# A change to a kernel

A Trainium2 kernel in Tile for eight cores. Each change is traced through the code before it is run; then its result is given, and at the end why.

## The inputs

From the reference program:

~~~python
D_MODEL = 1024
BATCH = 1
SEQ = 1024
DEPTH = 1
N_HEADS_DIFF = 8
HEAD_DIM_DIFF = 64
V_DIM_DIFF = 2 * HEAD_DIM_DIFF
Q_BLOCK = 128
N_HEADS_GLA = 4
KEY_DIM_GLA = D_MODEL // 2 // N_HEADS_GLA
VAL_DIM_GLA = D_MODEL // N_HEADS_GLA
GLA_RANK = 16
GLA_TAU = 16.0
GLA_CHUNK = 64
N_GROUPS = 4
EXPERTS_PER_GROUP = 8
N_EXPERTS = N_GROUPS * EXPERTS_PER_GROUP
TOP_K_IN_GROUP = 2
D_EXPERT = D_MODEL // 2
MOE_BLOCK = 128
LN_EPS = 1e-5
DEEPNORM_ALPHA = (2.0 * DEPTH) ** 0.25
DEEPNORM_BETA = (8.0 * DEPTH) ** -0.25
W_QA = N_HEADS_DIFF * 2 * HEAD_DIM_DIFF
W_KA = N_HEADS_DIFF * 2 * HEAD_DIM_DIFF
W_VA = N_HEADS_DIFF * V_DIM_DIFF
W_QB = N_HEADS_GLA * KEY_DIM_GLA
W_KB = N_HEADS_GLA * KEY_DIM_GLA
W_VB = N_HEADS_GLA * VAL_DIM_GLA
W_GB = N_HEADS_GLA * VAL_DIM_GLA
W_AB = GLA_RANK
W_GATES = 2 * D_MODEL
IN_WIDTHS = (W_QA, W_KA, W_VA, W_QB, W_KB, W_VB, W_GB, W_AB, W_GATES)
D_IN = W_QA + W_KA + W_VA + W_QB + W_KB + W_VB + W_GB + W_AB + W_GATES
~~~

The reference program's inputs, by name, type and shape, before any split over the cores:

~~~text
x: bfloat16 [1, 1024, 1024]
c: bfloat16 [1, 1024]
w_ada: bfloat16 [1, 1024, 6144]
b_ada: bfloat16 [1, 6144]
w_in: bfloat16 [1, 1024, 8208]
b_gates: bfloat16 [1, 2048]
w_alpha: bfloat16 [1, 16, 512]
b_alpha: bfloat16 [1, 512]
lambda_q1: bfloat16 [1, 64]
lambda_k1: bfloat16 [1, 64]
lambda_q2: bfloat16 [1, 64]
lambda_k2: bfloat16 [1, 64]
diff_norm_g: bfloat16 [1, 128]
gla_norm_g: bfloat16 [1, 256]
w_branch_a: bfloat16 [1, 1024, 1024]
w_branch_b: bfloat16 [1, 1024, 1024]
w_out: bfloat16 [1, 1024, 1024]
ln1_g: bfloat16 [1, 1024]
ln1_b: bfloat16 [1, 1024]
w_router_g: bfloat16 [1, 1024, 4]
b_router_g: bfloat16 [1, 4]
w_router_e: bfloat16 [1, 1024, 32]
b_router_e: bfloat16 [1, 32]
w_gate_e: bfloat16 [1, 32, 1024, 512]
w_up_e: bfloat16 [1, 32, 1024, 512]
w_down_e: bfloat16 [1, 32, 512, 1024]
ln2_g: bfloat16 [1, 1024]
ln2_b: bfloat16 [1, 1024]
~~~

## The kernel

This version passes the check below. Parts that the changes do not touch are left out, as marked.

~~~python
from contextlib import ExitStack
from concourse import bass, mybir
from concourse.masks import make_identity
from concourse.kernels.custom_comms.mesh import (
    tile_mesh_allgather_device,
    tile_mesh_alltoall_device,
)
G8 = [list(range(8))]
W8 = ("core_a", "core_b", "hbm")
BF = mybir.dt.bfloat16
F16 = mybir.dt.float16
F32 = mybir.dt.float32
I32 = mybir.dt.int32
A = mybir.ActivationFunctionType
OP = mybir.AluOpType
AX = mybir.AxisListType
ET = mybir.EngineType
EPS = 1e-5
ALPHA = 2.0 ** 0.25
# ... lines 20 to 26 left out
def kernel(tc, ins, outs):
    nc = tc.nc
    V, S, P, T = nc.vector, nc.scalar, nc.gpsimd, nc.tensor
# ... lines 30 to 35 left out
    with es:
        dram = es.enter_context(tc.tile_pool(name="dram", bufs=1, space=bass.MemoryType.DRAM))
        cp = es.enter_context(tc.sbuf_pool(name="const", bufs=1))
        sp2 = es.enter_context(tc.sbuf_pool(name="small2", bufs=2))
        big = es.enter_context(tc.sbuf_pool(name="big", bufs=1))
        ps = es.enter_context(tc.psum_pool(name="ps", bufs=1))
        def B(off_kb, shape, dt, name):
            return big.tile(shape, dt, name=name, offset=int(off_kb * KB))
        def PS(bank, shape, dt, name):
            return ps.tile(shape, dt, name=name, offset=2 * KB * bank)
        mmc = [0]
        def mm(shape, dt=F32):
            mmc[0] ^= 1
            return PS(mmc[0], shape, dt, f"mm{mmc[0]}")
        x_sb = cp.tile([128, 1024], BF, name="x_sb")
# ... lines 51 to 66 left out
        ident = cp.tile([128, 128], BF, name="ident")
# ... lines 68 to 70 left out
        u_all = dram.tile([1024, 1024], BF, name="u_all")
        y_part = dram.tile([1024, 1024], BF, name="y_part")
# ... lines 73 to 78 left out
        V.tensor_copy(out=cf[:], in_=ccol[:])
        ce = cp.tile([128, 1], F32, name="ce")
        S.activation(ce[:], cf[:], A.Tanh, scale=0.5)
        V.tensor_scalar(out=ce[:], in0=ce[:], scalar1=0.5, scalar2=0.5, op0=OP.mult, op1=OP.add)
        cond = cp.tile([128, 1], BF, name="cond")
        V.tensor_tensor(out=cond[:], in0=cf[:], in1=ce[:], op=OP.mult)
        def ln_stats(src, tag):
# ... lines 86 to 88 left out
            mv = sp2.tile([128, 2], F32, name="lnmv")
            V.bn_aggr(out=mv[:], in_=st[:].rearrange("p a b -> p (a b)"))
            rs = sp2.tile([128, 1], F32, name="lnrs")
# ... lines 92 to 94 left out
        mv, rs = ln_stats(x_sb, "ln1")
        xh = B(126.5, [128, 1024], BF, "xh")
        V.tensor_scalar(out=xh[:], in0=x_sb[:], scalar1=mv[:, 0:1], scalar2=rs[:], op0=OP.subtract, op1=OP.mult)
# ... lines 98 to 107 left out
        V.tensor_copy(out=adap[:, 0:16], in_=ps_a[:, 0:16])
        adaR = B(181.75, [128, 8, 16], F32, "adaR")
        with tc.collective(replica_groups=G8, shared_outs=[adaR[:], u[:]], sems=2) as cc:
            s0, s1 = cc.sems
            cc.remote_dma_broadcast_einops(adaR[:], adap[:, 0:16], remote_sem=s0, repeat="R p f -> S p R f")
            cc.remote_dma_broadcast_einops(u[:].rearrange("p r k t -> p r (k t)"), xhT[:], remote_sem=s1, repeat="R p f -> S p R f")
# ... lines 114 to 117 left out
            cc.wait_inc(s0, 16, acquire=[adaR[:]])
            cc.wait_inc(s1, 16, acquire=[u[:]])
        for q in range(1, 3):
            nc.sync.dma_start(out=wada[:, 2048 * q:2048 * q + 2048], in_=ins["w_ada"][0, :, 2048 * q:2048 * q + 2048])
        for at, off in ((0, 2048), (128, 4096), (272, 5120)):
# ... lines 123 to 142 left out
        with tc.issue_after(sent.ins), tc.issue_after(xh_done.ins):
# ... lines 144 to 177 left out
            tri = cp.tile([128, 128], BF, name="tri")
# ... lines 179 to 183 left out
            ones = cp.tile([128, 128], BF, name="ones")
# ... lines 185 to 191 left out
        V.tensor_copy(out=badT[:], in_=ps_b[:])
        V.tensor_reduce(out=adaT[:, 0:16], in_=adaR[:].rearrange("p r j -> p j r"), axis=AX.X, op=OP.add)
        V.tensor_tensor(out=adaT[:, 0:16], in0=adaT[:, 0:16], in1=badT[:, 0:16], op=OP.add)
        V.tensor_scalar(out=sc1p[:], in0=adaT[:, 8:16], scalar1=1.0, scalar2=None, op0=OP.add)
        for hh in range(2):
# ... lines 197 to 202 left out
        wg = B(0, [128, 4, 8, 512], BF, "wg")
# ... lines 204 to 252 left out
        wu = B(80, [128, 4, 8, 512], BF, "wu")
        wd = B(112, [128, 4, 4, 1024], BF, "wd")
        P.tensor_scalar(out=ggr[:], in0=ggr[:], scalar1=0.5, scalar2=None, op0=OP.mult)
        live = {}
# ... lines 257 to 268 left out
        def half(hh):
            return slice(512 * hh, 512 * hh + 512)
        def mmt(bank, key, shape, dt=F32):
# ... lines 272 to 299 left out
        def _(b, sl):
            p_ = mmt(sl["mm"][0], ("tok", b), [128, 512])
            for k in range(8):
                T.matmul(p_[:, 0:400], lhsT=u[:, b, k, :], rhs=w_tok[:, k, :], start=(k == 0), stop=(k == 7))
        @family("tka")
        def _(b, sl):
            p_ = live["tok", b]
            S.copy(Vv[:, b, :], p_[:, 0:272])
            t = sp2.tile([128, 128], F32, name="tg")
            S.activation(t[:], p_[:, 272:400], A.Tanh, scale=0.5)
# ... lines 310 to 318 left out
        def _(sl):
            V.tensor_tensor(out=lprod[:, 0, :], in0=lamt[:, 0, :], in1=lamt[:, 1, :], op=OP.mult)
            V.tensor_tensor(out=lprod[:, 1, :], in0=lamt[:, 2, :], in1=lamt[:, 3, :], op=OP.mult)
            V.tensor_reduce(out=lsum[:], in_=lprod[:], axis=AX.X, op=OP.add)
        @task("sv2")
        def _(sl):
            S.activation(lsum[:], lsum[:], A.Exp)
        @task("sv3")
        def _(sl):
            V.tensor_tensor(out=nlam[:], in0=lsum[:, 1:2], in1=lsum[:, 0:1], op=OP.subtract)
# ... lines 329 to 333 left out
        def _(ic, sl):
            i, c = divmod(ic, 10)
            L = 128 * (i + 1)
            if c == 0:
                live["su", i] = sp2.tile([128, 2], F32, name="su")
            p_ = PS(2 + 2 * c, [128, 512 if i < 4 else 1024], F32, f"S{c}")
            nh = (L + 511) // 512
            for hh in range(nh):
                e = min(L, 512 * hh + 512)
                last = hh == nh - 1
                T.matmul(p_[:, 512 * hh:e], lhsT=qA[c][:, 128 * i:128 * i + 128], rhs=kA[c][:, 512 * hh:e], start=True, stop=not last)
                if last:
                    T.matmul(p_[:, L - 128:L], lhsT=ident[:], rhs=cmask[:], start=False, stop=True)
            live["S", ic] = p_
        @family("M")
        def _(ic, sl):
            L = 128 * (ic // 10 + 1)
            nm = sp2.tile([128, 1], F32, name=f"nm{ic % 10}")
            V.tensor_reduce(out=nm[:], in_=live["S", ic][:, 0:L], axis=AX.X, op=OP.max, negate=True)
            live["nm", ic] = nm
        @family("E")
        def _(ic, sl):
# ... lines 356 to 361 left out
            S.activation(pt[:, 0:L], live.pop(("S", ic))[:, 0:L], A.Exp, bias=live.pop(("nm", ic))[:], accum_out=live["su", i][:, c:c + 1])
            live["P", ic] = pt
        @family("BL")
        def _(i, sl):
            L = 128 * (i + 1)
            su = live["su", i]
            r = sp2.tile([128, 2], F32, name="r")
            V.reciprocal(out=r[:], in_=su[:])
            cn = sp2.tile([128, 1], F32, name="cn")
# ... lines 371 to 373 left out
            V.scalar_tensor_tensor(out=at[:, 0:L], in0=live.pop(("P", 10 * i + 1))[:, 0:L], scalar=cn[:], in1=live.pop(("P", 10 * i))[:, 0:L], op0=OP.mult, op1=OP.add)
            live["at", i], live["r", i] = at, r
        @family("LM")
        def _(i, sl):
            lim = sp2.tile([128, 2], F32, name="lim")
            P.tensor_tensor(out=lim[:], in0=big2[:], in1=live.pop(("su", i))[:, 0:1].to_broadcast([128, 2]), op=OP.mult)
            r2 = sp2.tile([128, 1], F32, name="r2")
# ... lines 381 to 383 left out
        def _(i, sl):
            pt_ = PS(6, [128, 1024], BF, "tp")
            at = live.pop(("at", i))
            for j in range(i + 1):
                T.transpose(pt_[:, 128 * j:128 * j + 128], at[:, 128 * j:128 * j + 128], ident[:])
            live["tp", i] = pt_
        @family("C")
        def _(i, sl):
# ... lines 392 to 394 left out
            S.copy(aT[:, 0:L], live.pop(("tp", i))[:, 0:L])
            live["aT", i] = aT
        @family("PV")
        def _(i, sl):
            po = PS(7, [128, 128], F32, "po")
            aT = live.pop(("aT", i))
            for j in range(i + 1):
                T.matmul(po[:], lhsT=aT[:, 128 * j:128 * j + 128], rhs=Vv[:, j, 0:128], start=(j == 0), stop=(j == i))
            live["po", i] = po
        @family("OC")
        def _(i, sl):
            lim = live.pop(("lim", i))
            oc = sp2.tile([128, 128], F32, name="oc")
# ... lines 408 to 410 left out
        def _(i, sl):
            jk = sp2.tile([128, 128], F32, name="jk")
            sq = sp2.tile([128, 4], F32, name="sq")
            S.activation(jk[:], live["oc", i][:], A.Square, scale=live["r2", i][:], accum_out=sq[:, 0:1])
            live["sq", i] = sq
        @family("PW")
        def _(i, sl):
# ... lines 418 to 420 left out
            P.tensor_scalar(out=sq[:, 2:3], in0=sq[:, 0:1], scalar1=3.4028235e38 * 2.0 ** -20, scalar2=live.pop(("r2", i))[:], op0=OP.is_lt, op1=OP.mult)
# ... lines 422 to 427 left out
        def _(sl):
            p_ = mmt(sl["mm"][0], "dt", [16, 1024], BF)
            for b in range(8):
                T.transpose(p_[:, 128 * b:128 * b + 128], Vv[:, b, 256:272], ident[:])
        @task("da")
        def _(sl):
            live["abT"] = B(174.75, [16, 1024], BF, "abT")
            S.copy(live["abT"][:], live.pop("dt")[:])
        @family("dl")
        def _(hh, sl):
            q_ = mmt(sl["mm"][0], ("dl", hh), [128, 512])
            T.matmul(q_[:], lhsT=walp[:], rhs=live["abT"][:, half(hh)], start=True, stop=True)
        @family("db")
        def _(hh, sl):
            S.activation(az[:, half(hh)], live["dl", hh][:], A.Abs, bias=balf[:])
        @family("dz")
        def _(hh, sl):
            S.activation(z[:, half(hh)], live.pop(("dl", hh))[:], A.Identity, bias=balf[:])
        @task("dlog")
        def _(sl):
            S.activation(az[:], az[:], A.Exp, scale=-1.0)
            S.activation(az[:], az[:], A.Ln, bias=1.0)
        @task("ds1")
        def _(sl):
            V.scalar_tensor_tensor(out=z[:], in0=z[:], scalar=0.0, in1=az[:], op0=OP.min, op1=OP.subtract)
        @task("ds2")
        def _(sl):
            V.tensor_tensor_scan(out=Gc[:].rearrange("p c t -> p (c t)"), data0=rst[:], data1=z[:], initial=0.0, op0=OP.mult, op1=OP.add)
        @task("ds3")
        def _(sl):
            V.tensor_tensor(out=D[:], in0=Gc[:], in1=Gc[:, :, 31:32].to_broadcast([128, 16, 64]), op=OP.subtract)
# ... lines 459 to 462 left out
        def _(sl):
            S.activation(az[:], D[:].rearrange("p c t -> p (c t)"), A.Exp, scale=-1.0 / 16)
        @task("de2")
        def _(sl):
            S.activation(Ac[:], Gc[:, :, 63], A.Exp, scale=1.0 / 16)
            S.activation(Bc[:], D[:, :, 63], A.Exp, scale=1.0 / 16)
            S.activation(Cc[:], Gc[:, :, 31], A.Exp, scale=1.0 / 16)
        @task("de3")
        def _(sl):
            S.activation(z[:], D[:].rearrange("p c t -> p (c t)"), A.Exp, scale=1.0 / 16)
        for j, (nm_, w_) in enumerate((("ga", w_ga), ("gb", w_gb))):
            fams[nm_] = lambda hh, sl, w_=w_, nm_=nm_: chunk(w_, nm_, hh, sl)
            fams[nm_ + "e"] = lambda hh, sl, j=j, nm_=nm_: S.activation(gT[:, 4 * hh:4 * hh + 4, j, :], live.pop((nm_, hh))[:].rearrange("p (b t) -> p b t", t=128), A.Tanh, scale=0.5, bias=bgn[:, j:j + 1])
# ... lines 476 to 478 left out
        def _(hh, sl):
            V.tensor_tensor(out=kd[:, half(hh)], in0=live.pop(("kb", hh))[:], in1=az[:, half(hh)], op=OP.mult)
        @family("qbe")
        def _(hh, sl):
            V.scalar_tensor_tensor(out=qd[:, half(hh)], in0=live.pop(("qb", hh))[:], scalar=128.0 ** -0.5, in1=z[:, half(hh)], op0=OP.mult, op1=OP.mult)
        @family("gf")
        def _(q, sl):
            p_ = mmt(sl["mm"][0], ("gf", q), [128, 512], BF)
            for jj in range(4):
                b = 4 * q + jj
                T.transpose(p_[:, 128 * jj:128 * jj + 128], kd[:, 128 * b:128 * b + 128], ident[:])
        @family("gc")
        def _(q, sl):
# ... lines 492 to 496 left out
            S.copy(live["kt"][:, half(q)], live.pop(("gf", q))[:])
        @family("gk")
        def _(q, sl):
            kt = live["kt"]
            for hh in range(2):
                p_ = mmt(sl["mm"][hh], ("gk", q, hh), [128, 4, 128])
                for jj in range(4):
                    b = 4 * q + jj
                    T.matmul(p_[:, jj, :], lhsT=kt[64 * hh:64 * hh + 64, 128 * b:128 * b + 128], rhs=Vv[64 * hh:64 * hh + 64, b, 128:256], start=True, stop=True)
        @family("gv")
        def _(q, sl):
            kvv = live["kvb"][:].rearrange("p (b two) v -> p two b v", two=2)
            Bcv = Bc[:].rearrange("p (b two) -> p two b", two=2)
            for hh in range(2):
                V.tensor_tensor(out=kvv[:, hh, 4 * q:4 * q + 4, :], in0=live.pop(("gk", q, hh))[:], in1=Bcv[:, hh, 4 * q:4 * q + 4].rearrange("p (c o) -> p c o", o=1).to_broadcast([128, 4, 128]), op=OP.mult)
# ... lines 512 to 520 left out
        def _(q, sl):
            lo, hi = ((0, 7), (7, 15))[q]
            n = hi - lo
            e = V if q else P
            e.tensor_tensor(out=live["cs"][:, lo:hi, :], in0=live["St"][:, lo:hi, :], in1=Cc[:, lo + 1:hi + 1].rearrange("p (c o) -> p c o", o=1).to_broadcast([128, n, 128]), op=OP.mult)
        @family("gi")
        def _(q, sl):
            p_ = mmt(sl["mm"][0], ("gi", q), [128, 4, 128])
            for jj in range(4):
                s_ = slice(128 * (4 * q + jj), 128 * (4 * q + jj) + 128)
                T.matmul(p_[:, jj, :], lhsT=kd[:, s_], rhs=qd[:, s_], start=True, stop=True)
        @family("gm")
        def _(q, sl):
            if "am" not in live:
                live["am"] = B(180.75, [128, 8, 128], BF, "am")
            V.tensor_tensor(out=live["am"][:, 4 * q:4 * q + 4, :], in0=live.pop(("gi", q))[:], in1=gmask[:].rearrange("p (o t) -> p o t", o=1).to_broadcast([128, 4, 128]), op=OP.mult)
        @family("go")
        def _(q, sl):
            cs = live["cs"]
            p_ = mmt(sl["mm"][0], ("go", q), [128, 4, 128])
            for jj in range(4):
                b = 4 * q + jj
                T.matmul(p_[:, jj, :], lhsT=live["am"][:, b, :], rhs=Vv[:, b, 128:256], start=True, stop=False, skip_group_check=True)
                for hh in range(2):
                    cix = 2 * b + hh
                    if cix > 0:
                        T.matmul(p_[64 * hh:64 * hh + 64, jj, :], lhsT=qd[:, 64 * cix:64 * cix + 64], rhs=cs[:, cix - 1, :], start=False, stop=True, skip_group_check=True)
        @family("gq")
        def _(q, sl):
            for jj in range(4):
                jk = sp2.tile([128, 128], F32, name="jk")
                S.activation(jk[:], live["go", q][:, jj, :], A.Square, accum_out=sssq[:, 4 * q + jj:4 * q + jj + 1])
# ... lines 553 to 556 left out
        def _(sl):
            sv_ = sssq[:].rearrange("p (b o) -> p b o", o=1)
            V.tensor_copy(out=SNDb[:, :, 128:129], in_=sv_)
            return V.tensor_tensor(out=SNDb[:, :, 129:130], in0=sv_, in1=SNDb[:, :, 128:129], op=OP.subtract)
# ... lines 561 to 571 left out
"""
        def ada_take():
            V.tensor_reduce(out=adaT[:, 16:48], in_=adaR2[:].rearrange("p r j -> p j r"), axis=AX.X, op=OP.add)
# ... lines 575 to 578 left out
            V.tensor_tensor(out=alo[:], in0=adaT[:, 16:48], in1=ahi[:], op=OP.subtract)
        res_slots = {"m": "mm", "P": "P", "a": "at", "A": "aT"}
        with tc.collective(replica_groups=G8, shared_outs=[gts[:], adaR2[:], RCV[:], RCVb[:]], sems=4) as cc:
            sg_, s2, s0, s1 = cc.sems
            @task("gts")
            def _(sl):
                cc.remote_dma_broadcast_einops(gts[:], gT[:].rearrange("p b j t -> p b (j t)"), remote_sem=sg_, rearrange="R P S F -> S P R F")
                cc.remote_dma_broadcast_einops(adaR2[:], adap[:, 16:48], remote_sem=s2, repeat="R p f -> S p R f")
            with tc.manual_schedule(engines={ET.PE, ET.Activation, ET.DVE}):
                ps_a2 = PS(7, [128, 48], F32, "po")
                for j in range(16, 48):
                    T.matmul(ps_a2[:, j:j + 1], lhsT=wada[:, 128 * j:128 * j + 128], rhs=cond[:], start=True, stop=True)
# ... lines 591 to 604 left out
            cc.remote_dma_broadcast_einops(RCV[:], SND[:], remote_sem=s0, rearrange="R P S F -> S P R F")
            cc.remote_dma_broadcast_einops(RCVb[:], SNDb[:], remote_sem=s1, rearrange="R P S F -> S P R F")
            for t in (wu, wd):
                for g in range(4):
                    tc.keep_in_program_order(P.memset(t[0:1, g, 0, 0:1], 0.0))
            cc.wait_inc(s2, 16, acquire=[adaR2[:]])
            cc.wait_inc(sg_, 16, acquire=[gts[:]])
            cc.wait_inc(s0, 16, acquire=[RCV[:]])
            cc.wait_inc(s1, 16, acquire=[RCVb[:]])
        rows = {}
        for j, nm in enumerate(["ln1_g", "ln1_b", "ln2_g", "ln2_b"]):
            t = B(144 + 2 * j, [128, 1024], BF, "row_" + nm)
            nc.sync.dma_start(out=t[:], in_=ins[nm][0].partition_broadcast(128))
            rows[nm] = t
        load_expert(wu, "w_up_e", 8)
        load_expert(wd, "w_down_e", 4)
        arow = [B(152 + 4 * q, [128, 1024], F32, f"arow{q}") for q in range(4)]
        g1row, sh2row, sc2row, g2row = arow
        def spread(q, banks):
            for half_, bank in enumerate(banks):
                p_ = PS(bank, [128, 512], F32, f"sp{bank}")
                for jj in range(4):
                    k = 8 * q + 4 * half_ + jj
                    T.matmul(p_[:, 128 * jj:128 * jj + 128], lhsT=ahi[:, k:k + 1].to_broadcast([128, 128]), rhs=ident[:], start=True, stop=False)
                    T.matmul(p_[:, 128 * jj:128 * jj + 128], lhsT=alo[:, k:k + 1].to_broadcast([128, 128]), rhs=ident[:], start=False, stop=True)
                S.copy(arow[q][:, half(half_)], p_[:])
# ... lines 631 to 640 left out
        lo_, hi_ = slice(0, cut), slice(cut, 1024)
        def branch(q, j, w, src):
            p_ = PS(2 + 2 * q + j, [128, 4, 128], F32, f"br{q}{j}")
            for jj in range(4):
                n = 4 * q + jj
                for k in range(8):
                    T.matmul(p_[:, jj, :], lhsT=w[:, k, 128 * n:128 * n + 128], rhs=src[:, k, :], start=(k == 0), stop=(k == 7))
            pab[q, j] = p_
        def stats(src, done):
            st = sp2.tile([128, 2, 6], F32, name="lnst")
            for hh in range(2):
                done(hh)
                V.bn_stats(out=st[:, hh, :], in_=src[:, half(hh)])
            mv = sp2.tile([128, 2], F32, name="lnmv")
            V.bn_aggr(out=mv[:], in_=st[:].rearrange("p a b -> p (a b)"))
            rs = sp2.tile([128, 2], F32, name="lnrs2")
            P.tensor_scalar(out=rs[:, 0:1], in0=mv[:, 1:2], scalar1=EPS, scalar2=None, op0=OP.add)
            P.tensor_tensor(out=rs[:, 0:1], in0=rs[:, 0:1], in1=neghalf[:, 0:1], op=OP.pow)
            P.tensor_scalar(out=rs[:, 1:2], in0=mv[:, 0:1], scalar1=rs[:, 0:1], scalar2=-1.0, op0=OP.mult, op1=OP.mult)
            return mv, rs
        def norm_affine(out, src, mv, rs, grow, brow, tmp):
            S.activation(tmp[:, hi_], src[:, hi_], A.Identity, scale=rs[:, 0:1], bias=rs[:, 1:2])
            P.tensor_tensor(out=tmp[:, hi_], in0=tmp[:, hi_], in1=grow[:, hi_], op=OP.mult)
            P.tensor_tensor(out=out[:, hi_], in0=tmp[:, hi_], in1=brow[:, hi_], op=OP.add)
            for c_ in (half(0), slice(512, cut)):
                V.scalar_tensor_tensor(out=tmp[:, c_], in0=src[:, c_], scalar=mv[:, 0:1], in1=grow[:, c_], op0=OP.subtract, op1=OP.mult)
                V.scalar_tensor_tensor(out=out[:, c_], in0=tmp[:, c_], scalar=rs[:, 0:1], in1=brow[:, c_], op0=OP.mult, op1=OP.add)
        with tc.manual_schedule(engines={ET.PE, ET.Activation, ET.DVE}):
            ada_take()
            spread(0, (0, 1))
            for hf in range(2):
                p_ = PS(6 + hf, [128, 512], BF, f"oat{hf}")
                for jj in range(4):
                    T.transpose(p_[:, 128 * jj:128 * jj + 128], RCV[:, 4 * hf + jj, 0:128], ident[:])
                o_ = oaT[:, 4 * hf:4 * hf + 4, :].rearrange("p k t -> p (k t)")
                if hf == 0:
                    S.copy(o_, p_[:])
# ... lines 678 to 682 left out
            V.tensor_reduce(out=rs4[:], in_=ssq8[:].rearrange("p (h two) -> p h two", two=2), axis=AX.X, op=OP.add)
            P.tensor_scalar(out=rs4[:], in0=rs4[:], scalar1=1.0 / 256, scalar2=EPS, op0=OP.mult, op1=OP.add)
            P.tensor_tensor(out=rs4[:], in0=rs4[:], in1=neghalf[:], op=OP.pow)
            for h in range(4):
                V.tensor_scalar(out=diag[:, h, :], in0=ident[:], scalar1=rs4[:, h:h + 1], scalar2=None, op0=OP.mult)
            for hf in range(2):
                p_ = PS(6 + hf, [128, 512], F32, f"obt{hf}")
                for jj in range(4):
                    k = 4 * hf + jj
                    T.matmul(p_[:, 128 * jj:128 * jj + 128], lhsT=RCVb[:, k, 0:128], rhs=diag[:, k // 2, :], start=True, stop=True)
                o_ = obT[:, 4 * hf:4 * hf + 4, :].rearrange("p k t -> p (k t)")
                if hf == 0:
                    S.copy(o_, p_[:])
                else:
                    V.tensor_copy(out=o_, in_=p_[:])
            for q in range(2):
                V.scalar_tensor_tensor(out=ta[q][:], in0=gts[:, 4 * q:4 * q + 4, 0:128], scalar=1.0, in1=pab[q, 0][:], op0=OP.add, op1=OP.mult)
            spread(1, (0, 1))
            branch(0, 1, wbb, obT)
            branch(1, 1, wbb, obT)
            for q in range(2):
                V.scalar_tensor_tensor(out=tb[q][:], in0=gts[:, 4 * q:4 * q + 4, 128:256], scalar=1.0, in1=pab[q, 1][:], op0=OP.add, op1=OP.mult)
                V.tensor_tensor(out=mixT[:, 4 * q:4 * q + 4, :], in0=ta[q][:], in1=tb[q][:], op=OP.add)
            spread(2, (6, 7))
            py = [PS(hh, [128, 512], F32, f"mm{hh}") for hh in range(2)]
            for kk, hh in ((0, 0), (0, 1), (4, 0), (4, 1)):
                for k in range(kk, kk + 4):
                    T.matmul(py[hh][:], lhsT=mixT[:, k, :], rhs=wo[:, k, half(hh)], start=(k == 0), stop=(k == 7))
            spread(3, (4, 5))
            h1 = B(178, [128, 1024], F32, "h1")
            def h1_half(hh):
                V.tensor_tensor(out=h1[:, half(hh)], in0=py[hh][:], in1=g1row[:, half(hh)], op=OP.mult)
                V.scalar_tensor_tensor(out=h1[:, half(hh)], in0=x_sb[:, half(hh)], scalar=ALPHA, in1=h1[:, half(hh)], op0=OP.mult, op1=OP.add)
            mv, rs = stats(h1, h1_half)
            x1 = B(168, [128, 1024], F32, "x1")
            norm_affine(x1, h1, mv, rs, rows["ln1_g"], rows["ln1_b"], h1)
            mv, rs = stats(x1, lambda hh: None)
            u2 = B(174, [128, 1024], BF, "u2")
            norm_affine(u2, x1, mv, rs, sc2row, sh2row, h1)
        Wt = cp.tile([128, 8, 4], F32, name="Wt")
        Wt2 = cp.tile([128, 8, 4], F32, name="Wt2")
        Wd = cp.tile([128, 8, 4], F32, name="Wd")
        lg = cp.tile([128, 36], F32, name="lg")
        ngm = cp.tile([128, 1], F32, name="ngm")
        eg = cp.tile([128, 4], F32, name="eg")
        gw = cp.tile([128, 1], F32, name="gw")
        pen = cp.tile([128, 4], F32, name="pen")
        elm = cp.tile([128, 4, 8], F32, name="elm")
        m8 = cp.tile([128, 8], F32, name="m8")
        w12 = cp.tile([128, 4], F32, name="w12")
        u2T = B(172, [128, 8, 128], BF, "u2T")
        with tc.collective(replica_groups=G8, shared_outs=[u_all[:, :], Wd[:]], sems=3) as cc:
            s0, s1, s2 = cc.sems
            n0 = cc.remote_dma_broadcast_einops(u_all[:, 0:512], u2[:, 0:512], remote_sem=s0, repeat="R p f -> S (R p) f")
            with tc.manual_schedule(engines={ET.PE, ET.Activation, ET.DVE}):
                for hf in range(2):
                    p_ = PS(6 + hf, [128, 512], BF, f"u2t{hf}")
                    for jj in range(4):
                        k = 4 * hf + jj
                        T.transpose(p_[:, 128 * jj:128 * jj + 128], u2[:, 128 * k:128 * k + 128], ident[:])
                    o_ = u2T[:, 4 * hf:4 * hf + 4, :].rearrange("p k t -> p (k t)")
                    if hf == 0:
                        S.copy(o_, p_[:])
                    else:
                        V.tensor_copy(out=o_, in_=p_[:])
                pl = PS(2, [128, 36], F32, "pl")
                for k in range(8):
                    T.matmul(pl[:], lhsT=u2T[:, k, :], rhs=wrt[:, k, :], start=(k == 0), stop=(k == 7))
                V.tensor_tensor(out=lg[:], in0=pl[:], in1=brt[:], op=OP.add)
                V.tensor_reduce(out=ngm[:], in_=lg[:, 0:4], axis=AX.X, op=OP.max, negate=True)
                S.activation(eg[:], lg[:, 0:4], A.Exp, bias=ngm[:], accum_out=gw[:])
                V.tensor_scalar(out=pen[:], in0=lg[:, 0:4], scalar1=ngm[:], scalar2=0.0, op0=OP.add, op1=OP.is_equal)
                V.tensor_scalar(out=pen[:], in0=pen[:], scalar1=-1.0, scalar2=1e30, op0=OP.add, op1=OP.mult)
                V.tensor_tensor(out=elm[:], in0=lg[:, 4:36].rearrange("p (g j) -> p g j", g=4), in1=pen[:].rearrange("p (g o) -> p g o", o=1).to_broadcast([128, 4, 8]), op=OP.add)
                V.max(out=m8[:], in_=elm[:].rearrange("p g j -> p (g j)"))
                V.tensor_tensor(out=w12[:, 2:3], in0=m8[:, 1:2], in1=m8[:, 0:1], op=OP.subtract)
                S.activation(w12[:, 2:3], w12[:, 2:3], A.Exp)
                V.scalar_tensor_tensor(out=w12[:, 0:1], in0=w12[:, 2:3], scalar=1.0, in1=gw[:], op0=OP.add, op1=OP.mult)
                V.reciprocal(out=w12[:, 0:1], in_=w12[:, 0:1])
                V.tensor_tensor(out=w12[:, 1:2], in0=w12[:, 0:1], in1=w12[:, 2:3], op=OP.mult)
                elv = elm[:].rearrange("p g j -> p j g")
                V.tensor_scalar(out=Wt[:], in0=elv, scalar1=m8[:, 0:1], scalar2=w12[:, 0:1], op0=OP.is_equal, op1=OP.mult)
                V.tensor_scalar(out=Wt2[:], in0=elv, scalar1=m8[:, 1:2], scalar2=w12[:, 1:2], op0=OP.is_equal, op1=OP.mult)
                wt_done = V.tensor_tensor(out=Wt[:], in0=Wt[:], in1=Wt2[:], op=OP.add)
            cc.remote_dma_broadcast_einops(Wd[:], Wt[:], remote_sem=s1, rearrange="R P S F -> S P R F")
            n2 = cc.remote_dma_broadcast_einops(u_all[:, 512:1024], u2[:, 512:1024], remote_sem=s2, repeat="R p f -> S (R p) f")
# ... lines 769 to 951 stand in the diff
~~~

## The check

Each version is built for the chip and then run in the instruction-level simulator with its race detector on. The run must end, and the outputs must be finite and agree with the reference within bounds. A version can fail by a data race, a semaphore race, a deadlock, NaN or inf, wrong values, a read of memory that it has not written, or a refusal by the build. The simulator fills memory that was never written with NaN and refuses most reads of bytes that still belong to an earlier tile. Tile gives a tile its slot at its first write; tiles of one tag take their slots in the order in which the code first writes them, while other ready work may be reordered; a deadlock over slots is found when the kernel is built. The race detector takes semaphore waits and drains, with what follows from them, as order. Queue order serves between TensorE's matmuls and transposes, except in the row-tile case below; on another engine it does not order a compute instruction's write after an earlier compute instruction's read, whatever the distance. It also counts as data races, when nothing orders them, two engines on one PSUM bank and 32-partition quadrant, reads included; two matmuls from different row tiles of one tiling mode into one bank and quadrant; and two Pool instructions in which different Q7 cores both read or both write the same 16 partitions, the cores being counted from each operand's start partition. A wait on an engine's compute instruction covers its earlier compute instructions. Most reads of SBUF or PSUM bytes last written under another tensor's name are refused, padding included.

## Change 1, to the kernel above

~~~diff
--- before.py
+++ after.py
@@ -769,183 +769,203 @@
             cc.wait_inc(s1, 16, acquire=[Wd[:]])
             cc.wait_inc(s0, n0, acquire=[u_all[:, 0:512]])
             cc.wait_inc(s2, n2, acquire=[u_all[:, 512:1024]])
+        N_PASS = 4
         ifr = cp.tile([128, 128], BF, name="ifr")
         P.iota(ifr[:], pattern=[[1, 128]], base=0, channel_multiplier=0, allow_small_or_imprecise_dtypes=True)
-        if32 = cp.tile([128, 32], F32, name="if32")
-        P.iota(if32[:], pattern=[[1, 32]], base=0, channel_multiplier=0, allow_small_or_imprecise_dtypes=True)
-        gb8 = cp.tile([128, 4], F32, name="gb8")
-        P.iota(gb8[:], pattern=[[1024, 4]], base=0, channel_multiplier=0, allow_small_or_imprecise_dtypes=True)
-        jb = cp.tile([1, 4, 8], F32, name="jb")
-        P.iota(jb[:], pattern=[[0, 4], [128, 8]], base=0, channel_multiplier=0, allow_small_or_imprecise_dtypes=True)
+        ift = cp.tile([128, N_PASS, 4, 2], F32, name="ift")
+        P.iota(ift[:], pattern=[[256, N_PASS], [1024, 4], [128, 2]], base=0, channel_multiplier=0, allow_small_or_imprecise_dtypes=True)
+        gb8 = cp.tile([1, 8, 4], BF, name="gb8")
+        P.iota(gb8[:], pattern=[[0, 8], [1024, 4]], base=0, channel_multiplier=0, allow_small_or_imprecise_dtypes=True)
+        jb = cp.tile([1, N_PASS, 4, 2], F32, name="jb")
+        P.iota(jb[:], pattern=[[256, N_PASS], [0, 4], [128, 2]], base=0, channel_multiplier=0, allow_small_or_imprecise_dtypes=True)
         vals = cp.tile([128, 8, 4], BF, name="vals")
         P.iota(vals[:, :, 0:1], pattern=[[0, 8], [0, 1]], base=0, channel_multiplier=1, allow_small_or_imprecise_dtypes=True)
-        P.iota(vals[:, :, 1:2], pattern=[[1, 8], [0, 1]], base=1, channel_multiplier=0, allow_small_or_imprecise_dtypes=True)
-        one32 = cp.tile([128, 4, 8], F32, name="one32")
-        V.memset(one32[:], 1.0)
-        V.memset(one32[:, :, 0:1], 0.0)
+        P.iota(vals[:, :, 1:2], pattern=[[128, 8], [0, 1]], base=2048, channel_multiplier=0, allow_small_or_imprecise_dtypes=True)
         xg = [B(32 + 2 * j, [128, 1024], BF, f"xg{j}") for j in range(8)]
-        xTg = [B(48 + 8 * j, [128, 8, 512], BF, f"xTg{j}") for j in range(2)]
-        hT = B(64, [128, 4, 512], BF, "hT")
-        sgt = [B(68 + j, [128, 512], BF, f"sgt{j}") for j in range(2)]
-        yr = [B(70 + 2 * j, [128, 1024], BF, f"yr{j}") for j in range(4)]
+        xTg = [B(48 + 4 * j, [128, 8, 256], BF, f"xTg{j}") for j in range(2)]
+        hT = [B(56 + 2 * j, [128, 4, 256], BF, f"hT{j}") for j in range(2)]
+        sgt = [B(60 + j, [128, 2, 256], BF, f"sgt{j}") for j in range(2)]
+        yr = [B(62 + 2 * j, [128, 1024], BF, f"yr{j}") for j in range(8)]
         for t in xg:
             P.memset(t[:], 0.0)
-        with tc.issue_after(wt_done.ins):
-            for t in sgt:
-                V.memset(t[:], 0.0)
-            V.memset(hT[:], 0.0)
+        pgu = [PS(j, [128, 2, 256], F32, f"pgu{j}") for j in range(4)]
         M = cp.tile([128, 8, 4], BF, name="M")
-        V.tensor_scalar(out=M[:], in0=Wd[:], scalar1=0.0, scalar2=None, op0=OP.is_gt)
         wtk = cp.tile([128, 8, 1], F32, name="wtk")
-        V.tensor_reduce(out=wtk[:, :, 0], in_=Wd[:], axis=AX.X, op=OP.add)
-        V.tensor_copy(out=vals[:, :, 2:3], in_=wtk[:])
-        V.tensor_tensor(out=vals[:, :, 3:4], in0=wtk[:], in1=vals[:, :, 2:3], op=OP.subtract)
-        pcnt = PS(7, [128, 256], F32, "pcnt")
+        pcnt = PS(7, [128, 128], F32, "pcnt")
         Mf = M[:].rearrange("p b g -> p (b g)")
-        T.matmul(pcnt[:, 0:32], lhsT=tri[:], rhs=Mf, start=True, stop=True)
-        T.matmul(pcnt[:, 32:64], lhsT=ones[:], rhs=Mf, start=True, stop=True)
-        tot = cp.tile([128, 4, 8], F32, name="tot")
-        V.tensor_copy(out=tot[:], in_=pcnt[:, 32:64].rearrange("p (b g) -> p g b", g=4))
-        scn = cp.tile([128, 4, 8], F32, name="scn")
-        V.tensor_tensor_scan(out=scn[:].rearrange("p g b -> p (g b)"), data0=one32[:].rearrange("p g b -> p (g b)"), data1=tot[:].rearrange("p g b -> p (g b)"), initial=0.0, op0=OP.mult, op1=OP.add)
-        ex = cp.tile([128, 4, 8], F32, name="ex")
-        V.tensor_tensor(out=ex[:], in0=scn[:], in1=tot[:], op=OP.subtract)
         pos = cp.tile([128, 8, 4], F32, name="pos")
-        V.tensor_tensor(out=pos[:], in0=pcnt[:, 0:32].rearrange("p (b g) -> p b g", g=4), in1=ex[:].rearrange("p g b -> p b g"), op=OP.add)
-        V.tensor_tensor(out=pos[:], in0=pos[:], in1=gb8[:].rearrange("p (o g) -> p o g", o=1).to_broadcast([128, 8, 4]), op=OP.add)
-        V.tensor_tensor(out=pos[:], in0=pos[:], in1=M[:], op=OP.mult)
         posb = cp.tile([128, 8], F32, name="posb")
-        V.tensor_reduce(out=posb[:], in_=pos[:], axis=AX.X, op=OP.add)
-        posi = cp.tile([128, 8], I32, name="posi")
-        V.tensor_scalar(out=posi[:], in0=posb[:], scalar1=-1.0, scalar2=None, op0=OP.add)
-        pj = cp.tile([128, 2, 8], I32, name="pj")
-        V.tensor_scalar(out=pj[:, 0, :], in0=posi[:], scalar1=7, scalar2=None, op0=OP.arith_shift_right)
-        V.tensor_scalar(out=pj[:, 1, :], in0=posi[:], scalar1=127, scalar2=None, op0=OP.bitwise_and)
-        pjf = cp.tile([128, 2, 8], F32, name="pjf")
-        V.tensor_copy(out=pjf[:], in_=pj[:])
+        pin = cp.tile([128, 8], F32, name="pin")
+        pii = cp.tile([128, 8], I32, name="pii")
+        pti = cp.tile([128, 8], F32, name="pti")
         OHp = B(174, [128, 8, 128], BF, "OHp")
-        OHi = cp.tile([128, 8, 32], BF, name="OHi")
-        Vt = B(176, [128, 8, 32, 4], BF, "Vt")
-        def colb(ap, shape):
-            return ap.to_broadcast(shape)
-        V.tensor_tensor(out=OHi[:], in0=if32[:].rearrange("p (o i) -> p o i", o=1).to_broadcast([128, 8, 32]), in1=pjf[:, 0, :].rearrange("p (b o) -> p b o", o=1).to_broadcast([128, 8, 32]), op=OP.is_equal)
-        for b in range(8):
-            V.tensor_scalar(out=OHp[:, b, :], in0=ifr[:], scalar1=pjf[:, 1, b:b + 1], scalar2=None, op0=OP.is_equal)
-        for q in range(4):
-            V.tensor_tensor(out=Vt[:, :, :, q], in0=OHi[:], in1=vals[:, :, q:q + 1].to_broadcast([128, 8, 32]), op=OP.mult)
-        for b in range(8):
-            T.matmul(pcnt[:, 128:256], lhsT=OHp[:, b, :], rhs=Vt[:, b].rearrange("p i c -> p (i c)"), start=(b == 0), stop=(b == 7))
-        sv = cp.tile([128, 32, 4], F32, name="sv")
-        V.tensor_copy(out=sv[:].rearrange("p i c -> p (i c)"), in_=pcnt[:, 128:256])
-        idf = cp.tile([128, 32], F32, name="idf")
-        V.tensor_scalar(out=idf[:], in0=sv[:, :, 1], scalar1=-1.0, scalar2=128.0, op0=OP.add, op1=OP.mult)
-        sidx = cp.tile([128, 32], I32, name="sidx")
-        V.tensor_tensor(out=sidx[:], in0=idf[:], in1=sv[:, :, 0], op=OP.add)
-        wsl = cp.tile([128, 32], F32, name="wsl")
-        V.tensor_tensor(out=wsl[:], in0=sv[:, :, 2], in1=sv[:, :, 3], op=OP.add)
-        ri = cp.tile([1, 48], I32, name="ri")
+        OHi = cp.tile([128, 8, 8], BF, name="OHi")
+        Vt = cp.tile([128, 8, 8, 4], BF, name="Vt")
+        sidx = [cp.tile([128, 8], I32, name=f"sidx{p}") for p in range(2)]
+        wsl = [cp.tile([128, 8], F32, name=f"wsl{p}") for p in range(2)]
         cg = cp.tile([1, 4], F32, name="cg")
-        V.tensor_copy(out=cg[:], in_=scn[0:1, :, 7])
-        V.tensor_scalar(out=ri[:, 0:4], in0=cg[:], scalar1=1.0, scalar2=512.0, op0=OP.max, op1=OP.min)
-        cg2 = cp.tile([1, 4], F32, name="cg2")
-        V.tensor_scalar(out=cg2[:], in0=cg[:], scalar1=-512.0, scalar2=1.0, op0=OP.add, op1=OP.max)
-        V.tensor_copy(out=ri[:, 4:8], in_=cg2[:])
-        V.tensor_reduce(out=ri[:, 8:9], in_=cg[:], axis=AX.X, op=OP.max)
-        act = cp.tile([1, 4, 8], F32, name="act")
-        V.tensor_tensor(out=act[:], in0=jb[:], in1=cg[:].rearrange("p (g o) -> p g o", o=1).to_broadcast([1, 4, 8]), op=OP.is_lt)
-        V.tensor_scalar(out=ri[:, 16:48], in0=act[:].rearrange("p g j -> p (g j)"), scalar1=511.0, scalar2=1.0, op0=OP.mult, op1=OP.add)
+        cgp = cp.tile([1, 4], F32, name="cgp")
+        act = cp.tile([1, N_PASS, 4, 2], F32, name="act")
+        ri = cp.tile([1, 12 * N_PASS + 8], I32, name="ri")
+        r_n, r_t, r_c = 0, 4 * N_PASS, 12 * N_PASS
+        def slots_of(p):
+            V.tensor_tensor(out=OHi[:], in0=ift[:, p].rearrange("p (o g) j -> p o (g j)", o=1).to_broadcast([128, 8, 8]), in1=pti[:].rearrange("p (b o) -> p b o", o=1).to_broadcast([128, 8, 8]), op=OP.is_equal)
+            for q in range(4):
+                V.tensor_tensor(out=Vt[:, :, :, q], in0=OHi[:], in1=vals[:, :, q:q + 1].to_broadcast([128, 8, 8]), op=OP.mult)
+        def slots_done(p):
+            ps_ = PS(4, [128, 8, 4], F32, "pslot")
+            for b in range(8):
+                T.matmul(ps_[:], lhsT=OHp[:, b, :], rhs=Vt[:, b], start=(b == 0), stop=(b == 7))
+            sv = sp2.tile([128, 8, 4], F32, name="sv")
+            V.tensor_copy(out=sv[:], in_=ps_[:])
+            V.scalar_tensor_tensor(out=sidx[p % 2][:], in0=sv[:, :, 1], scalar=-2048.0, in1=sv[:, :, 0], op0=OP.add, op1=OP.add)
+            V.tensor_tensor(out=wsl[p % 2][:], in0=sv[:, :, 2], in1=sv[:, :, 3], op=OP.add)
         why = "counts lie in 0..1024 by construction"
-        pu = [PS(2 + j, [128, 512], F32, f"pu{j}") for j in range(2)]
-        for t in pu:
-            S.copy(t[:], x_sb[:, 0:512])
+        def load_pe(col, hi):
+            return nc.values_load(ri[0:1, col:col + 1], engines=[ET.PE], min_val=1, max_val=hi, skip_runtime_bounds_check_because=why)
         scat = []
         def gather(p, g):
-            for j in range(4):
-                i = 8 * g + 4 * p + j
-                t = xg[(4 * g + j) % 8]
-                P.indirect_dma_start(out=t[:], out_offset=None, in_=u_all[:, :], in_offset=bass.IndirectOffsetOnAxis(ap=sidx[:, i:i + 1], axis=0), bounds_check=1023, oob_is_err=False)
-        def expert_in(p, g):
+            for j in range(2):
+                i = 2 * g + j
+                P.indirect_dma_start(out=xg[i][:], out_offset=None, in_=u_all[:, :], in_offset=bass.IndirectOffsetOnAxis(ap=sidx[p % 2][:, i:i + 1], axis=0), bounds_check=1023, oob_is_err=False)
+        def expert_in(g):
             xt = xTg[g % 2]
-            for j in range(4):
-                t = xg[(4 * g + j) % 8]
-                p_ = PS(4 + j % 2, [128, 1024], BF, f"tx{j % 2}")
+            for j in range(2):
+                p_ = PS(4 + j, [128, 1024], BF, f"tx{j}")
                 for k in range(8):
-                    T.transpose(p_[:, 128 * k:128 * k + 128], t[:, 128 * k:128 * k + 128], ident[:])
+                    T.transpose(p_[:, 128 * k:128 * k + 128], xg[2 * g + j][:, 128 * k:128 * k + 128], ident[:])
                 pv = p_[:].rearrange("p (k t) -> p k t", k=8)
-                S.copy(xt[:, 0:4, 128 * j:128 * j + 128], pv[:, 0:4, :])
-                V.tensor_copy(out=xt[:, 4:8, 128 * j:128 * j + 128], in_=pv[:, 4:8, :])
-        def expert(p, g):
-            n_v = nc.values_load(ri[0:1, 4 * p + g:4 * p + g + 1], engines=[ET.PE, ET.Activation], min_val=1, max_val=512, skip_runtime_bounds_check_because=why)
-            rp, ra = T.shape_register(0), S.shape_register(0)
+                if j == 0:
+                    S.copy(xt[:, :, 0:128], pv)
+                else:
+                    V.tensor_copy(out=xt[:, :, 128:256], in_=pv)
+        def expert_up(g, n_v):
+            rp = T.shape_register(0)
             T.move_shape([rp], [[(1, n_v)]])
-            S.move_shape([ra], [[(1, n_v)]])
             xt = xTg[g % 2]
-            for m in range(4):
-                pg = mm([128, 512])
-                for (dst, w) in ((pg, wg), (pu[m % 2], wu)):
-                    for k in range(8):
-                        T.matmul(dst[:].shape_from_register(rp), lhsT=w[:, g, k, 128 * m:128 * m + 128], rhs=xt[:, k, :].shape_from_register(rp), start=(k == 0), stop=(k == 7))
-                sg = sgt[m % 2]
-                S.activation(sg[:].shape_from_register(ra), pg[:].shape_from_register(ra), A.Silu)
-                V.tensor_tensor(out=hT[:, m, :], in0=sg[:], in1=pu[m % 2][:], op=OP.mult)
-        def expert_down(p, g):
-            for j in (3, 2, 1, 0):
-                i = 8 * g + 4 * p + j
-                n2 = nc.values_load(ri[0:1, 16 + i:17 + i], engines=[ET.PE, ET.Activation, ET.DVE], min_val=1, max_val=512, skip_runtime_bounds_check_because=why)
-                rp2, ra2, rv2 = T.shape_register(1 + j % 2), S.shape_register(1 + j % 2), V.shape_register(j % 2)
-                T.move_shape([rp2], [[(1, n2)]])
-                S.move_shape([ra2], [[(1, n2)]])
-                V.move_shape([rv2], [[(1, n2)]])
-                yt = yr[j]
+            for mh in range(2):
+                pg, pu = pgu[2 * mh], pgu[2 * mh + 1]
+                for m2 in range(2):
+                    m = 2 * mh + m2
+                    for dst, w in ((pg, wg), (pu, wu)):
+                        for k in range(8):
+                            T.matmul(dst[:, m2, :].shape_from_register(rp), lhsT=w[:, g, k, 128 * m:128 * m + 128], rhs=xt[:, k, :].shape_from_register(rp), start=(k == 0), stop=(k == 7))
+                S.activation(sgt[mh][:], pg[:], A.Silu)
+                V.tensor_tensor(out=hT[g % 2][:, 2 * mh:2 * mh + 2, :], in0=sgt[mh][:], in1=pu[:], op=OP.mult)
+        def expert_down(p, g, n2s):
+            for j in range(2):
+                i = 2 * g + j
+                rp = T.shape_register(1 + j)
+                T.move_shape([rp], [[(1, n2s[j])]])
+                yt = yr[i]
                 for hh in range(2):
-                    p_ = PS(6 + hh, [128, 512], F32, f"py{hh}")
+                    p_ = py_[hh]
                     for k in range(4):
-                        T.matmul(p_[:].shape_from_register(rp2), lhsT=hT[:, k, 128 * j:128 * j + 128], rhs=wd[:, g, k, 512 * hh:512 * hh + 512].shape_from_register(rp2), start=(k == 0), stop=(k == 3))
+                        T.matmul(p_[:].shape_from_register(rp), lhsT=hT[g % 2][:, k, 128 * j:128 * j + 128], rhs=wd[:, g, k, half(hh)].shape_from_register(rp), start=(k == 0), stop=(k == 3))
                     if hh == 0:
-                        S.activation(yt[:, 0:512].shape_from_register(ra2), p_[:].shape_from_register(ra2), A.Copy, scale=wsl[:, i:i + 1])
+                        S.activation(yt[:, half(hh)], p_[:], A.Copy, scale=wsl[p % 2][:, i:i + 1])
                     else:
-                        V.tensor_scalar(out=yt[:, 512:1024].shape_from_register(rv2), in0=p_[:].shape_from_register(rv2), scalar1=wsl[:, i:i + 1], scalar2=None, op0=OP.mult)
-                sc_i = P.indirect_dma_start(out=y_part[:, :], out_offset=bass.IndirectOffsetOnAxis(ap=sidx[:, i:i + 1], axis=0), in_=yt[:], in_offset=None, bounds_check=1023, oob_is_err=False)
+                        V.tensor_scalar(out=yt[:, half(hh)], in0=p_[:], scalar1=wsl[p % 2][:, i:i + 1], scalar2=None, op0=OP.mult)
+                sc_i = P.indirect_dma_start(out=y_part[:, :], out_offset=bass.IndirectOffsetOnAxis(ap=sidx[p % 2][:, i:i + 1], axis=0), in_=yt[:], in_offset=None, bounds_check=1023, oob_is_err=False)
                 if p == 0:
                     if scat:
                         tc.declare_no_dep(sc_i.ins, group="scatter", reason="disjoint rows")
                     tc.add_to_no_dep_group("scatter", sc_i.ins)
                     scat.append(sc_i)
-        for t in yr:
-            S.copy(t[:], x_sb[:])
-        def expert_pass(p):
-            gather(p, 0)
-            gather(p, 1)
-            expert_in(p, 0)
+        py_ = {}
+        with tc.manual_schedule(engines={ET.PE, ET.Activation, ET.DVE}):
+            for t in pgu:
+                S.copy(t[:].rearrange("p a n -> p (a n)"), x_sb[:, 0:512])
+            V.tensor_scalar(out=M[:], in0=Wd[:], scalar1=0.0, scalar2=None, op0=OP.is_gt)
+            T.matmul(pcnt[:, 0:32], lhsT=ones[0:1, :], rhs=gb8[:].rearrange("p b g -> p (b g)"), start=True, stop=False, skip_group_check=True)
+            T.matmul(pcnt[:, 0:32], lhsT=tri[:], rhs=Mf, start=False, stop=False, skip_group_check=True)
+            for d in range(1, 8):
+                T.matmul(pcnt[:, 4 * d:32], lhsT=ones[:], rhs=Mf[:, 0:32 - 4 * d], start=False, stop=(d == 7), skip_group_check=True)
+            V.tensor_reduce(out=wtk[:, :, 0], in_=Wd[:], axis=AX.X, op=OP.add)
+            V.tensor_copy(out=vals[:, :, 2:3], in_=wtk[:])
+            V.tensor_tensor(out=vals[:, :, 3:4], in0=wtk[:], in1=vals[:, :, 2:3], op=OP.subtract)
+            V.tensor_tensor(out=pos[:], in0=pcnt[:, 0:32].rearrange("p (b g) -> p b g", g=4), in1=M[:], op=OP.mult)
+            V.tensor_reduce(out=posb[:], in_=pos[:], axis=AX.X, op=OP.add)
+            pc2 = PS(6, [128, 4], F32, "pc2")
+            for b in range(8):
+                T.matmul(pc2[:], lhsT=ones[:], rhs=Mf[:, 4 * b:4 * b + 4], start=(b == 0), stop=(b == 7))
+            V.tensor_scalar(out=pii[:], in0=posb[:], scalar1=-1.0, scalar2=None, op0=OP.add)
+            V.tensor_scalar(out=pii[:], in0=pii[:], scalar1=127, scalar2=None, op0=OP.bitwise_and)
+            V.tensor_copy(out=pin[:], in_=pii[:])
+            V.scalar_tensor_tensor(out=pti[:], in0=posb[:], scalar=-1.0, in1=pin[:], op0=OP.add, op1=OP.subtract)
+            slots_of(0)
+            for b in range(8):
+                V.tensor_scalar(out=OHp[:, b, :], in0=ifr[:], scalar1=pin[:, b:b + 1], scalar2=None, op0=OP.is_equal)
+            S.copy(cg[:], pc2[0:1, :])
+            slots_done(0)
+            for p in range(N_PASS):
+                V.tensor_scalar(out=cgp[:], in0=cg[:], scalar1=-256.0 * p, scalar2=1.0, op0=OP.add, op1=OP.max)
+                V.tensor_scalar(out=ri[:, r_n + 4 * p:r_n + 4 * p + 4], in0=cgp[:], scalar1=256.0, scalar2=None, op0=OP.min)
+            V.tensor_tensor(out=act[:], in0=jb[:], in1=cg[:].rearrange("p (o g e) -> p o g e", o=1, e=1).to_broadcast([1, N_PASS, 4, 2]), op=OP.is_lt)
+            V.tensor_scalar(out=ri[:, r_t:r_t + 8 * N_PASS], in0=act[:].rearrange("p a g j -> p (a g j)"), scalar1=511.0, scalar2=1.0, op0=OP.mult, op1=OP.add)
+            V.tensor_copy(out=ri[:, r_c:r_c + 4], in_=cg[:])
+            V.tensor_reduce(out=ri[:, r_c + 4:r_c + 5], in_=cg[:], axis=AX.X, op=OP.max)
             for g in range(4):
-                expert(p, g)
+                gather(0, g)
+            n_v = [load_pe(r_n + g, 256) for g in range(4)]
+            n_2 = [load_pe(r_t + i, 512) for i in range(8)]
+            for hh in range(2):
+                py_[hh] = PS(6 + hh, [128, 512], F32, f"py{hh}")
+            S.copy(py_[0][:], x_sb[:, 0:512])
+            V.tensor_copy(out=py_[1][:], in_=x_sb[:, 0:512])
+            expert_in(0)
+            for g in range(4):
+                expert_up(g, n_v[g])
                 if g + 1 < 4:
-                    expert_in(p, g + 1)
-                if g + 2 < 4:
-                    gather(p, g + 2)
-                expert_down(p, g)
-        expert_pass(0)
-        mx = nc.values_load(ri[0:1, 8:9], min_val=0, max_val=1024, skip_runtime_bounds_check_because=why)
-        with tc.If(mx > 512):
-            expert_pass(1)
+                    expert_in(g + 1)
+                expert_down(0, g, n_2[2 * g:2 * g + 2])
+        def count_of(col):
+            return nc.values_load(ri[0:1, col:col + 1], min_val=0, max_val=1024, skip_runtime_bounds_check_because=why)
+        mx = count_of(r_c + 4)
+        with tc.If(mx > 256):
+            for p in range(1, N_PASS):
+                slots_of(p)
+                slots_done(p)
+                for g in range(4):
+                    c_g = count_of(r_c + g)
+                    with tc.If(c_g > 256 * p):
+                        gather(p, g)
+                        expert_in(g)
+                        expert_up(g, load_pe(r_n + 4 * p + g, 256))
+                        expert_down(p, g, [load_pe(r_t + 8 * p + 2 * g + j, 512) for j in range(2)])
         yR = B(32, [128, 8, 1024], BF, "yR")
+        h2 = B(178, [128, 1024], F32, "h2")
+        ob = B(176, [128, 1024], BF, "ob")
+        oall = B(48, [128, 8, 1024], BF, "oall")
         fence_t = cp.tile([1, 8], F32, name="fence_t")
         fence = P.memset(fence_t[:], 0.0)
         for sc_i in scat:
             tc.add_manual_dep(fence.ins, sc_i.ins.name, mybir.DependencyInfo(mybir.DependencyClass.Sync, mybir.DependencyReason.DATA), reason="all rows written")
         with tc.issue_after(fence.ins):
-            tile_mesh_alltoall_device(tc, yR[:], y_part[:, :], "R (S t) d -> S t R d", replica_groups=G8)
-        h2 = B(178, [128, 1024], F32, "h2")
+            with tc.collective(replica_groups=G8, shared_outs=[yR[:]], sems=2) as cc:
+                sems = cc.sems
+                for hh in range(2):
+                    cc.remote_dma_broadcast_einops(yR[:, :, half(hh)], y_part[:, half(hh)], remote_sem=sems[hh], rearrange="R (S t) d -> S t R d")
+                for hh in range(2):
+                    cc.wait_inc(sems[hh], 16, acquire=[yR[:, :, half(hh)]])
+        with tc.manual_schedule(engines={ET.PE, ET.Activation, ET.DVE}):
+            py2 = []
+            for hh in range(2):
+                p_ = PS(hh, [128, 512], F32, f"mm{hh}")
+                for r_ in range(8):
+                    T.matmul(p_[:], lhsT=ident[:], rhs=yR[:, r_, half(hh)], start=(r_ == 0), stop=(r_ == 7))
+                py2.append(p_)
+            def h2_half(hh):
+                V.tensor_tensor(out=h2[:, half(hh)], in0=py2[hh][:], in1=g2row[:, half(hh)], op=OP.mult)
+                V.scalar_tensor_tensor(out=h2[:, half(hh)], in0=x1[:, half(hh)], scalar=ALPHA, in1=h2[:, half(hh)], op0=OP.mult, op1=OP.add)
+            mv, rs = stats(h2, h2_half)
+            norm_affine(ob, h2, mv, rs, rows["ln2_g"], rows["ln2_b"], h2)
+        ov = outs[0][0].rearrange("(r p) f -> p r f", p=128)
+        with tc.collective(replica_groups=G8, shared_outs=[oall[:]], sems=2) as cc:
+            sems = cc.sems
+            for hh in range(2):
+                cc.remote_dma_broadcast_einops(oall[:, :, half(hh)], ob[:, half(hh)], remote_sem=sems[hh], repeat="R p f -> S p R f")
+            for hh in range(2):
+                cc.wait_inc(sems[hh], 16, acquire=[oall[:, :, half(hh)]])
         for hh in range(2):
-            sl_ = slice(512 * hh, 512 * hh + 512)
-            p_ = PS(hh, [128, 512], F32, f"mm{hh}")
-            for r_ in range(8):
-                T.matmul(p_[:], lhsT=ident[:], rhs=yR[:, r_, sl_], start=(r_ == 0), stop=(r_ == 7))
-            V.tensor_tensor(out=h2[:, sl_], in0=p_[:], in1=g2row[:, sl_], op=OP.mult)
-            V.scalar_tensor_tensor(out=h2[:, sl_], in0=x1[:, sl_], scalar=ALPHA, in1=h2[:, sl_], op0=OP.mult, op1=OP.add)
-        mv, rs = stats(h2, lambda hh: None)
-        ob = B(176, [128, 1024], BF, "ob")
-        norm_affine(ob, h2, mv, rs, rows["ln2_g"], rows["ln2_b"], h2)
-        oall = B(48, [128, 8, 1024], BF, "oall")
-        tile_mesh_allgather_device(tc, oall[:], ob[:], "R p f -> S p R f", replica_groups=G8)
-        nc.sync.dma_start(out=outs[0][0].rearrange("(r p) f -> p r f", p=128), in_=oall[:])
+            nc.sync.dma_start(out=ov[:, :, half(hh)], in_=oall[:, :, half(hh)])
~~~

### Trace

1. The diff, hunk by hunk.
- Constants: `ift`, `gb8` [1,8,4], `jb` and `vals` column 1 (2048+128b); `if32` and `one32` go.
- SBUF: `xTg` halves to 256 columns, `hT` becomes a pair, `yr` grows to eight; `Vt` moves to `cp`.
- PSUM: `pgu` in banks 0-3, `pslot`/`tx0` 4, `tx1` 5, `pc2`/`py0` 6, `pcnt`/`py1` 7.
- Slot search: the scan becomes accumulating matmuls; passes hold 256 slots per group.
- Experts: two token tiles per group, full-width evacuation, the `yr` initialisation removed.
- Overflow: three passes under nested `tc.If`.
- Tail: both mesh helpers become collectives in halves, two semaphores each; `h2`, `ob` manually scheduled.

2. SBUF layout in KiB. `xg` 32..48; `xTg` is 8·256·2 = 4 each, 48..56; `hT` 4·256·2 = 2 each, 56..60; `sgt` 1 each, 60..62; `yr` 62..78. `wg` ends at 32 and `wu` begins at 80. `yR` 32..48 covers `xg`; `oall` 48..64 covers `xTg`, `hT`, `sgt` and `yr[0]`, whose scatters are accessors its release includes. `OHp` at 174..176 follows `u2`, `ob` uses 176..178, `h2` 178..182. In `cp`, `Vt` adds 512 bytes while `OHi` shrinks from 512 to 128 and several 128-byte tiles go. No overlap of live tiles.

3. Are positions right? `pcnt[:, 0:32]` starts with ones·`gb8`, giving 1024g in every row (1024, 2048, 3072 are exact in bf16). `tri` adds the in-block count. For d=1, columns 4..32 gain block b-1; for d=4, columns 16..32 gain block b-4; for d=7, columns 28..32 gain block 0. Block 7 thus gets all seven predecessors. A token at group 2, rank 300 gives `posb` = 2349; minus 1 is 2348; `& 127` is 44; `pti` = 2304 = 2048+256+0, which is `ift` at p=1, g=2, j=0. An unrouted token gives -1, `pin` 127, `pti` -128, which matches no `ift`. Correct.

4. Do those accumulations order safely? The K=1 matmul reads only partition 0 and the next reads 128 rows. Are these different row tiles of one tiling mode? The one begins at row 0 with a small tile, the other spans the array, so they are not two row tiles of one mode; both begin at row 0. Only the first has `start=True`, so the Trainium skill's PSUM page gives accumulation for the rest: it clears the bank's bits, then its own write sets columns 0..31. The partial `stop` flags carry `skip_group_check`, and that page says `last_mm` has no effect. No fault follows.

5. Slot values. `vals` column 1 spans 2048..2944 in steps of 128; bf16 spacing there is 16, so it is exact. A filled slot gives -2048+2048+128b+t. An empty slot gives -2048, outside 0..1023, with `oob_is_err=False`; the old empty value was -128, likewise negative. Its weight is 0 and its scatter is dropped. The gather leaves the row at the `memset` zero or an earlier finite row.

6. Partial PSUM writes. `expert_up` writes `n_v` columns (1..256) of each half, then `S.activation(sgt[mh][:], pg[:], A.Silu)` reads all 512. Who wrote the rest? `S.copy(t[:].rearrange("p a n -> p (a n)"), x_sb[:, 0:512])` fills every `pgu` under the same tile. Likewise `py_[0]` and `py_[1]` are filled before `n2` may be 1. Stale columns are finite and feed only dropped rows. In one bank the m2=0 group ends before m2=1 clears bits. Closed by those copies.

7. `yr` lost its initialisation. `S.activation(yt[:, half(hh)], ...)` and the VectorE twin now write full 512-column halves, so every byte is written before the scatter. `xTg` gets 0:128 from ScalarE and 128:256 from VectorE; `hT` gets both `mh` halves.

8. Bank conflicts. ScalarE reads bank 4 while VectorE reads bank 5, and never the same bank as before. Silu reads banks 0 and 2, the product banks 1 and 3; down-projection uses 6 and 7 apart. `pcnt`, `pc2` and `pslot` are read by one engine each, through tracked tiles.

9. Does slot order lock? On bank 4: `pslot`, then `tx0` for g=0..3, then `pslot` again in the overflow. `pc2` is last read by `S.copy(cg[:], pc2[0:1, :])`, before `py_[0]` is first written; `pcnt` by the `pos` product before `py_[1]`. All precede in the manual order. The Pool gathers need `sidx[0]`, written in `slots_done(0)` before any transpose waits on them. `ri` columns 0..15, 16..47, 48..51 and 52 are written before each load; size 56.

10. Counts. `cg`=300 gives n=256 at p=0, 44 at p=1. Tile flags: `jb` 256p+128j < 300 yields 512 for 0, 128, 256 and 1 for 384. p=3 covers up to 1024. The `act` operands have three free dimensions, within the 3-D pattern of `tensor_tensor`.

11. Overflow ordering. Scatters of p=0 carry the no-dep group on disjoint rows, since a token meets one group; those of p≥1 are ordinary writes. `sidx[p % 2]`, `wsl` and `Vt` are reused through tracked accesses. Twelve PE values are live at once in pass 0; the Trainium skill does not say how many registers there are.

12. Tail. The fence waits for eight scatters, and `issue_after(fence.ins)` holds the sends. `"R (S t) d -> S t R d"` on [1024,512] gives t=128, R=8, d=512, matching `yR[:, :, half(hh)]`. Each half has its own semaphore, with 16 as for `RCV` and `adaR`, which are SBUF destinations as well. The u_all sends used a returned count, but their destination is DRAM. The half-0 matmuls need only the first acquire. `oall` repeats the `adaR` pattern and the output DMAs split likewise.

13. Weighing: no line yields a certain fault. The riskiest new accesses are the full reads of partly written `pgu` and `py_`, closed by the preloading copies. Remaining doubt lies in the fixed count of 16 from a DRAM source, nested-If building and the K=1 accumulation. The forecast is that it passes.

Verdict before the run: it passes the check (chance of passing: 71 in 100).

### Result

The version passed the check.

## Why change 1 passed

A near version deadlocked:

~~~text
concourse.bass_interp.DeadlockException: Deadlock detected!
Tile pslot_2339 (needed by I-2340, InstMatmult from kernel.py::817) is waiting for a slot of tag 'offset=12288 bytes=2048 bufs=1 align_bytes=32' of pool 'ps' (bufs=1); all of that tag's slots are held by py0_1829.
If the tiles on a line above must be live at the same time, raise bufs= for their tag or give some of them another tag.
If tiles on the same bytes must be live at the same time, give one of them other bytes, for example with offset= or a larger ring window.
Core 0, ins I-2341, InstMatmult from kernel.py::817 deadlocked waiting for instruction I-2340, InstMatmult from kernel.py::817 to start in instruction I-2341
[cut]
~~~

From that version to this one:

~~~diff
--- before.py
+++ after.py
@@ -797,4 +797,5 @@
         posb = cp.tile([128, 8], F32, name="posb")
         pin = cp.tile([128, 8], F32, name="pin")
+        pii = cp.tile([128, 8], I32, name="pii")
         pti = cp.tile([128, 8], F32, name="pti")
         OHp = B(174, [128, 8, 128], BF, "OHp")
@@ -813,5 +814,5 @@
                 V.tensor_tensor(out=Vt[:, :, :, q], in0=OHi[:], in1=vals[:, :, q:q + 1].to_broadcast([128, 8, 8]), op=OP.mult)
         def slots_done(p):
-            ps_ = PS(6, [128, 8, 4], F32, "pslot")
+            ps_ = PS(4, [128, 8, 4], F32, "pslot")
             for b in range(8):
                 T.matmul(ps_[:], lhsT=OHp[:, b, :], rhs=Vt[:, b], start=(b == 0), stop=(b == 7))
@@ -889,5 +890,7 @@
             for b in range(8):
                 T.matmul(pc2[:], lhsT=ones[:], rhs=Mf[:, 4 * b:4 * b + 4], start=(b == 0), stop=(b == 7))
-            V.tensor_scalar(out=pin[:], in0=posb[:], scalar1=-1.0, scalar2=128.0, op0=OP.add, op1=OP.mod)
+            V.tensor_scalar(out=pii[:], in0=posb[:], scalar1=-1.0, scalar2=None, op0=OP.add)
+            V.tensor_scalar(out=pii[:], in0=pii[:], scalar1=127, scalar2=None, op0=OP.bitwise_and)
+            V.tensor_copy(out=pin[:], in_=pii[:])
             V.scalar_tensor_tensor(out=pti[:], in0=posb[:], scalar=-1.0, in1=pin[:], op0=OP.add, op1=OP.subtract)
             slots_of(0)
~~~

The change could most easily have broken on slot order in the single-slot PSUM banks. `slots_done` runs in pass 0 and again inside `tc.If(mx > 256)`, so `pslot` needs its bank again, once for each of the three overflow passes.

Here it is `ps_ = PS(4, [128, 8, 4], F32, "pslot")`. In the changed lines bank 4 otherwise holds `tx0`, a tile that each `expert_in` call makes anew and that is last read by `S.copy(xt[:, :, 0:128], pv)`. When the overflow block asks for bank 4, the last pass-0 `tx0` has no later reader and can be released.

The near version had `PS(6, ...)`. Bank 6 also carries `py0`, made once by `py_[hh] = PS(6 + hh, ...)` and used again by every later `expert_down`, the overflow ones included. The message says this: `pslot_2339` waits for `offset=12288`, which is 6 · 2048 bytes, held by `py0_1829`. The overflow `expert_down` uses that `py0` must outlive depend on the later `pslot`, through `sidx` and the gathers, so neither could proceed.

The other differing lines, `OP.mod` against `pii` with `bitwise_and`, hold no PSUM tile and do not appear in the message. What they would have done alone is not run.

On a chip. No chip run of this version is shown, and a pass in the simulator leaves that open.

The trace in hindsight. The forecast was right. Step 9 decided it: it lists bank 4 as `pslot`, `tx0`, then `pslot` again, and places the last reads of `pc2` and `pcnt` before the `py_` writes. It does not say that `py_` stays live through the overflow passes, which is what made bank 6 fatal.

Step 12 sets the `u_all` sends apart by destination, "The u_all sends used a returned count, but their destination is DRAM.", though no printed line makes `u_all` Shared. Step 13's doubt about "the fixed count of 16 from a DRAM source" is misplaced, because the source does not enter into it. For these sends the destination decides: eight senders add 2 each, 16, for the SBUF `yR`, and 32 in all for a Shared destination.

The pass settles the doubts over nested `If` building, twelve live PE values and the K=1 matmul for the checker only. Step 4 assumed a small tile for the K=1 matmul, which no printed line gives, and step 11 left the number of registers open.

To carry over. When a change re-requests a one-slot PSUM bank in a later block, check that no tile made once in that bank still has uses after the request; a tile remade at each use can give the bank back.
